# Two-layer trunk: attention, SSD, linear recurrence, routed experts, final norm

A Trainium2 kernel in Tile, and a series of changes to it. Each change is traced through the code, then its result is given.

The kernel runs two layers, each with three branches (attention, an SSD recurrence, a gated linear recurrence) that are merged and projected, followed by a routed expert stage with a fallback block for overflow. Weights stream from HBM through `Ring` into tiles of one `page` tag with 42 slots, and `Job.prepare` splits those of the jobs other than `ada`, `lru` and `dt` into a high and a low `F32R` part for `mm3`. Shorter-lived tiles share the `half` tag of 11 slots, and matmul results go through eight PSUM tiles in two tags. `Pages.live` is a count kept by the Python code to bound prefetch; the slots themselves are released by the last access of each tile. Semaphores come from tracked reads and writes of tiles, and generator threads in `Side` interleave branch work with the weight products.

## The inputs

The reference program's inputs, by name, type and shape:

~~~text
x: float32 [1, 256, 1024]
c: float32 [1, 1024]
positions: int32 [1, 256]
ada_w: float32 [2, 1024, 6144]
ada_b: float32 [2, 6144]
norm1_g: float32 [2, 1024]
norm2_g: float32 [2, 1024]
w_in: float32 [2, 1024, 16416]
ssd_conv_w: float32 [2, 4, 4096]
ssd_conv_b: float32 [2, 4096]
ssd_dt_bias: float32 [2, 32]
ssd_a_log: float32 [2, 32]
ssd_d: float32 [2, 32]
ssd_norm_g: float32 [2, 2048]
lru_conv_w: float32 [2, 4, 1280]
lru_conv_b: float32 [2, 1280]
lru_w_r: float32 [2, 16, 80, 80]
lru_b_r: float32 [2, 1280]
lru_w_i: float32 [2, 16, 80, 80]
lru_b_i: float32 [2, 1280]
lru_lambda: float32 [2, 1280]
w_br_attn: float32 [2, 512, 1024]
w_br_ssd: float32 [2, 2048, 1024]
w_br_lru: float32 [2, 1280, 1024]
w_out: float32 [2, 1024, 1024]
router_wg: float32 [2, 1024, 4]
router_bg: float32 [2, 4]
router_we: float32 [2, 1024, 4, 8]
router_be: float32 [2, 4, 8]
exp_w_gate: float32 [2, 32, 1024, 512]
exp_w_up: float32 [2, 32, 1024, 512]
exp_w_down: float32 [2, 32, 512, 1024]
final_g: float32 [1024]
~~~

## The kernel

This version passes the check below. Parts that the changes do not touch are left out, as marked.

~~~python
import math
from collections import deque
from contextlib import ExitStack, nullcontext
import numpy as np
import concourse.bass as bass
import concourse.tile as tile
from concourse import mybir
F32 = mybir.dt.float32
F32R = mybir.dt.float32r
I32 = mybir.dt.int32
AF = mybir.ActivationFunctionType
OP = mybir.AluOpType
AX = mybir.AxisListType
DEPTH = 2
EPS = 1e-6
NEG = -1e30
CAP = 64
N_PAGES, N_HALF = 42, 11
DENSE, BRANCH, OUT, MOE = (4, 8), (99, 9), (99, 4), (99, 0)
IF_AT, MOE_IF, MOE_CLAIM, MOE_LAST = 8, 6, 7, 3
LEAD, OUT_LEAD = 4, 3
Q0, K0, V0, Z0, X0, DT0, LG0, LX0, MG0 = 0, 1536, 3072, 4608, 6656, 10752, 10784, 12064, 13344
def _chunks():
    ch = []
    def put(kind, i, c0, n=512):
        ch.append((kind, i, [(c0, c0 + n)]))
    b0, c0 = X0 + 2048, X0 + 3072
    for s in range(2):
        put("B", s, b0 + 512 * s)
        put("C", s, c0 + 512 * s)
        put("X", 2 * s, X0 + 1024 * s)
        put("X", 2 * s + 1, X0 + 1024 * s + 512)
        for i in (2 * s, 2 * s + 1):
            put("z", i, Z0 + 512 * i)
    for g in range(3):
        put("v", g, V0 + 512 * g)
    for hp in range(4):
        for kind, base in (("q", Q0), ("k", K0)):
            ch.append((kind, hp, [(base + (8 * g + 2 * hp + j) * 64 + 32 * e, base + (8 * g + 2 * hp + j) * 64 + 32 * e + 32)
                                  for e in range(2) for g in range(3) for j in range(2)]))
    for n in range(2):
        put("m", (n, 1), MG0 + 1024 + 512 * n)
    put("lx", 0, LX0)
    put("lx", 1, LX0 + 512)
    ch.append(("lxg", 0, [(LX0 + 1024, LX0 + 1280), (LG0, LG0 + 256)]))
    put("lg", 0, LG0 + 256)
    put("lg", 1, LG0 + 768)
    for b in (0, 2):
        for n in range(2):
            put("m", (n, b), MG0 + 1024 * b + 512 * n)
    return ch
CHUNKS = _chunks()
CHUNK_W = [sum(hi - lo for lo, hi in pieces) for _, _, pieces in CHUNKS]
CHUNK_AT = [1024 * sum(CHUNK_W[:i]) for i in range(len(CHUNKS) + 1)]
def _straddles(i):
    return 0 < i < 10 and (128 * i) % 80 != 0
LRU_B = [0]
for _i in range(10):
    LRU_B.append(LRU_B[-1] + (4 if _straddles(_i) else 2))
_COLS = {}
_nc = 0
# ... lines 62 to 65 left out
NCOL = _nc
MODC = _COLS["cw"][0]
_CONST = {}
def _consts():
    i = np.arange(128)
    parts = []
    def put(name, a):
        off = sum(p.shape[1] for p in parts)
        _CONST[name] = (off, off + a.shape[1])
        parts.append(np.ascontiguousarray(a, dtype=np.float32))
    le = (i[:, None] <= i[None, :]).astype(np.float32)
    put("ident", np.eye(128))
    put("le", le)
    put("ones", np.ones((128, 1)))
    put("gt", 1.0 - le)
    put("sel", i[:, None] % 32 == 0)
    put("fold", i[:, None] % 32 == np.arange(32)[None, :])
    put("freq", np.broadcast_to((np.float32(10000.0) ** (-np.arange(32, dtype=np.float32) / np.float32(32)))[None],
                                (128, 32)))
    put("slot", np.broadcast_to(np.arange(1, CAP + 1, dtype=np.float32)[None], (128, CAP)))
    put("w4", np.broadcast_to(np.arange(4, 0, -1, dtype=np.float32)[None], (128, 4)))
    put("w8", np.broadcast_to(np.arange(8, 0, -1, dtype=np.float32)[None], (128, 8)))
    masks = []
    for dil, win in ((1, 128), (4, 512), (16, 2048)):
        d = 128 + i[:, None] - np.arange(256)[None, :]
        masks.append(np.where((d >= 0) & (d <= win) & (d % dil == 0), 0.0, NEG))
    put("mask", np.concatenate(masks, axis=1))
    return np.concatenate(parts, axis=1)
CONSTS = _consts()
EARLY = _CONST["mask"][0]
def bc(ap, shape):
    return ap.to_broadcast(shape)
class Pages:
    def __init__(self, pool, n):
        self.pool, self.n, self.live, self.on_free = pool, n, 0, None
    def get(self, shape, dtype, name):
        assert self.live < self.n, name
        self.live += 1
        return self.pool.tile(shape, dtype, name=name, tag="page")
    def free(self, n=1):
        self.live -= n
        if self.on_free:
            self.on_free()
class Ring:
    def __init__(self, nc, pages, loads):
        self.nc, self.pages, self.loads = nc, pages, deque(loads)
        self.ready = deque()
        self.reserve = 0
        self.ahead = 8
        pages.on_free = self.pump
        self.on = False
    def start(self):
        self.on = True
        self.pump()
    def pump(self):
        while self.on and self.loads and len(self.ready) < self.ahead and self.pages.live < self.pages.n - self.reserve:
            self.issue()
    def issue(self):
        shape, src = self.loads.popleft()
        t = self.pages.get(shape, F32, "w")
        self.last = self.nc.sync.dma_start(t, src).ins
        self.ready.append(t)
    def take(self):
        if not self.ready:
            self.issue()
        t = self.ready.popleft()
        self.pump()
        return t
class Side:
    def __init__(self):
        self.clock, self.threads = 0, []
    def add(self, gen):
        self.threads.append([self.clock, gen])
# ... lines 139 to 150 left out
    def drain(self, keep=0):
        while len(self.threads) > keep:
            self.tick(99)
def trunk(tc, a, out):
    nc = tc.nc
    ctx = ExitStack()
    with ctx:
        cpool = ctx.enter_context(tc.tile_pool(name="const", bufs=1))
        small = ctx.enter_context(tc.tile_pool(name="small", bufs=1))
        ppool = ctx.enter_context(tc.tile_pool(name="pages", bufs=N_PAGES))
        psum = ctx.enter_context(tc.tile_pool(name="ps", bufs=1, space=bass.MemoryType.PSUM))
        Trunk(tc, nc, a, out, cpool, small, ppool, psum).run()
class Trunk:
    def __init__(self, tc, nc, a, out, cpool, small, ppool, psum):
        self.tc, self.nc, self.a, self.out = tc, nc, a, out
        self.cpool, self.small, self.psum = cpool, small, psum
        self.pages = Pages(ppool, N_PAGES)
        self.side = Side()
        self.table_op = None
    def const(self, name):
        lo, hi = _CONST[name]
        return self.cn[:, lo:hi]
    def col(self, l, name):
        lo, hi = _COLS[name]
        if lo < MODC:
            return self.modc[:, l, lo:hi]
        assert l == self.cols_of
        return self.cols[:, lo - MODC:hi - MODC]
    def k(self, shape, name, bufs=2, dtype=F32):
        return self.small.tile(shape, dtype, name=name, tag=name, bufs=bufs)
    def half(self, shape, name, dtype=F32):
        return self.small.tile(shape, dtype, name=name, tag="half", bufs=N_HALF)
    def warm(self, f, after):
        t = self.k([128, 1], "warm", 1)
        self.act(t, after, f, scale=0.0)
    def pm(self):
        t = self.psum.tile([128, 512], F32, name="pm", tag="pm", bufs=4)
        return t
    def ps(self):
        t = self.psum.tile([128, 512], F32, name="pside", tag="pside", bufs=4)
        return t
    def after(self, ins):
        return self.tc.issue_after(ins) if ins else nullcontext()
    def mm(self, o, l, r, start=True, stop=True):
        return self.nc.tensor.matmul(o, l, r, start=start, stop=stop, skip_group_check=True)
    def mm3(self, o, lh, ll, rh, rl, start, stop):
        self.mm(o, lh, rh, start, False)
        self.mm(o, lh, rl, False, False)
        self.mm(o, ll, rh, False, stop)
    def tr(self, o, i):
        self.nc.tensor.transpose(o, i, self.ident)
    def act(self, o, i, f, chain=False, **kw):
        if not chain and f in (AF.Copy, AF.Identity, AF.Square):
            self.nc.scalar.activation(out=o, in_=i, func=f, **kw)
            return
        with self.after(self.table_op):
            self.table_op = self.nc.scalar.activation(out=o, in_=i, func=f, **kw).ins
    def copy(self, o, i):
        self.nc.scalar.activation(out=o, in_=i, func=AF.Copy)
    def tt(self, o, x, y, op):
        self.nc.vector.tensor_tensor(out=o, in0=x, in1=y, op=op)
    def ts(self, o, x, s1, op0, s2=None, op1=None):
        if op1 is None:
            self.nc.vector.tensor_scalar(o, x, s1, None, op0=op0)
        else:
            self.nc.vector.tensor_scalar(o, x, s1, s2, op0=op0, op1=op1)
    def stt(self, o, x, s, y, op0, op1):
        self.nc.vector.scalar_tensor_tensor(out=o, in0=x, scalar=s, in1=y, op0=op0, op1=op1)
    def rmax(self, o, x):
        self.nc.vector.tensor_reduce(out=o, in_=x, axis=AX.X, op=OP.max)
    def rsum(self, o, x):
        self.nc.vector.tensor_reduce(out=o, in_=x, axis=AX.X, op=OP.add)
    def split_act(self, hi, lo, src):
        self.copy(hi, src)
        self.tt(lo, src, hi.bitcast(F32), OP.subtract)
    def run(self):
        nc, a = self.nc, self.a
        self.cn = self.cpool.tile([128, CONSTS.shape[1]], F32, name="cn")
        self.modc = self.cpool.tile([128, DEPTH, MODC], F32, name="modc")
        self.x = [self.pages.get([128, 1024], F32, f"x{b}") for b in range(2)]
        cT = self.cpool.tile([128, 8], F32, name="cT")
        pos = self.cpool.tile([128, 2], I32, name="pos")
        nc.scalar.dma_start(cT, a["c"])
        for b in range(2):
            nc.scalar.dma_start(self.x[b], a["x"][b * 128:(b + 1) * 128])
        nc.scalar.dma_start(self.modc, a["modc"])
        nc.scalar.dma_start(self.cn[:, 0:EARLY], a["consts"][:, 0:EARLY])
        nc.gpsimd.dma_start(pos, a["positions"])
        self.load_cols(0)
        self.ident = self.const("ident")
        self.eps = self.cpool.tile([128, 1], F32, name="eps")
        nc.vector.memset(self.eps, EPS)
        self.ler = self.cpool.tile([128, 128], F32R, name="ler")
        self.oner = self.cpool.tile([128, 1], F32R, name="oner")
        self.gtr = self.cpool.tile([128, 128], F32R, name="gtr")
        self.acol = [self.cpool.tile([128, 32], F32, name=f"acol{l}") for l in range(DEPTH)]
        ca = self.k([128, 8], "ca", 1)
        self.act(ca, cT, AF.Silu)
        self.c32 = self.cpool.tile([128, 8, 32], F32, name="c32")
# ... lines 250 to 260 left out
        with self.after(self.ring.last):
            nc.sync.dma_start(self.cn[:, EARLY:], a["consts"][:, EARLY:])
        self.pos_in = pos
        for l in range(DEPTH):
            self.layer(l, jobs[l])
        self.final()
    def load_cols(self, l):
        self.cols = self.k([128, NCOL - MODC], "cols", 1)
        self.rows = self.k([128, 100], "rows", 1)
        self.nc.gpsimd.dma_start(self.cols, self.a["cols"][l])
        self.nc.gpsimd.dma_start(self.rows, self.a["rows"][l])
        self.cols_of = l
    def rope_tables(self, pos):
        nc = self.nc
        pf = self.k([128, 2], "pf", 1)
        nc.vector.tensor_copy(pf, pos)
        self.cos = self.cpool.tile([128, 2, 32], F32, name="cos")
        self.sin = self.cpool.tile([128, 2, 32], F32, name="sin")
        self.nsin = self.cpool.tile([128, 2, 32], F32, name="nsin")
        t = self.half([128, 2, 2, 32], "ang")
        ang, kk = t[:, 0], t[:, 1]
        for b in range(2):
            self.ts(ang[:, b], self.const("freq"), pf[:, b:b + 1], OP.mult)
        big = 12582912.0
        self.ts(kk, ang, 1.0 / (2 * math.pi), OP.mult, big, OP.add)
        self.ts(kk, kk, big, OP.subtract)
        c1 = 6.28125
        c2 = 0.0019350051879882812
        c3 = 2 * math.pi - c1 - c2
        for c in (c1, c2, c3):
            self.stt(ang, kk, -c, ang, OP.mult, OP.add)
        self.ts(ang, ang, math.pi - 1e-6, OP.min, -(math.pi - 1e-6), OP.max)
        self.act(self.sin, ang, AF.Sin)
        self.stt(kk, ang, -1.0, ang, OP.mult, OP.max)
        self.ts(kk, kk, -1.0, OP.mult, math.pi / 2, OP.add)
        self.act(self.cos, kk, AF.Sin)
        self.ts(self.nsin, self.sin, -1.0, OP.mult)
    def ada_job(self, l, n, kind, i):
        return Job(self, "ada", [([128, 2, 512], self.a["ada_w"][l, n, q]) for q in range(4)], (l, n, kind, i))
    def gate_page(self, l, i):
        g = self.gate[l, i] = self.pages.get([128, 1024], F32, "gate")
        src = self.a["ada_b"][l:l + 1, (2 + 3 * i) * 1024:(3 + 3 * i) * 1024]
        self.nc.gpsimd.dma_start(g, bass.AP(tensor=src.tensor, offset=src.offset, ap=[[0, 128], [1, 1024]]))
    def spread(self, p, row, start=True):
        self.mm(p, self.const("le")[0:1], row, start, True)
    def ada_finish(self, job):
# ... lines 307 to 328 left out
    def rstd(self, o, ss, n):
        self.act(o, ss, AF.Sqrt, scale=1.0 / n, bias=self.eps)
        self.nc.vector.reciprocal(o, o)
    def square(self, b, n, ss, junk):
        self.act(junk, self.x[b][:, 512 * n:512 * n + 512], AF.Square, accum_out=ss[:, n:n + 1])
        if n == 0:
            self.ts(ss[:, 0:1], ss[:, 0:1], 1.0 / 1024, OP.mult, EPS, OP.add)
    def rms(self, ss):
        r = self.k([128, 1], "rs", 4)
        self.act(r, ss[:, 1:2], AF.Sqrt, scale=1.0 / 1024, bias=ss[:, 0:1])
        self.nc.vector.reciprocal(r, r)
        return r
    def norm(self, b, junk):
        ss = self.k([128, 2], "ss", 4)
        for n in range(2):
            self.square(b, n, ss, junk[:, 512 * n:512 * n + 512])
        return self.rms(ss)
    def dense_claim(self):
        self.hT, self.hh, self.hl = [[self.pages.get([128, 4, 256], d, n) for h in range(2)]
                                     for n, d in (("hT", F32), ("hh", F32R), ("hl", F32R))]
    def dense_norm(self, l):
        self.dg = []
        for b in range(2):
            d = self.half([128, 128], "dg")
            self.ts(d, self.ident, self.norm(b, self.hh[b].rearrange("p k t -> p (k t)")), OP.mult)
            self.dg.append(d)
    def dense_x(self, h):
        for kp in (2 * h, 2 * h + 1):
            p = self.ps().rearrange("p (k t) -> p k t", k=2)
            for k in range(2):
                kc = 2 * kp + k
                for b in range(2):
                    self.mm(p[:, k, b * 128:(b + 1) * 128], self.x[b][:, kc * 128:(kc + 1) * 128], self.dg[b])
            self.dense_xT[kp] = p
    def dense_T(self, l, h):
        for i in range(2):
            s = slice(2 * i, 2 * i + 2)
            self.modulate(l, 0, 2 * h + i, self.dense_xT[2 * h + i])
            self.split_act(self.hh[h][:, s], self.hl[h][:, s], self.hT[h][:, s])
            self.prepare_to(2 * h + i + 1 if l else i + 1)
        self.pages.free()
# ... lines 370 to 379 left out
    def x_T(self, kp, xn):
        p = self.ps().rearrange("p (k t) -> p k t", k=2)
        for k in range(2):
            kc = 2 * kp + k
            for b in range(2):
                self.tr(p[:, k, b * 128:(b + 1) * 128], xn[b][:, kc * 128:(kc + 1) * 128])
        return p
# ... lines 387 to 410 left out
    def layer_jobs(self, l):
# ... lines 412 to 445 left out
        B, C, X = ([(j, q) for q in range(4)] for j in (main[0], main[1], main[2]))
# ... lines 447 to 463 left out
    def layer(self, l, phases):
# ... lines 465 to 467 left out
        if l == 0:
            self.gate = {}
            E = mybir.EngineType
# ... lines 471 to 483 left out
    def begin(self, jobs, lead=LEAD):
        self.seq, self.split_to = jobs, 0
        self.prepare_to(lead)
    def prepare_to(self, n):
        while self.split_to < min(n, len(self.seq)):
            j, q = self.seq[self.split_to]
            if q is not None:
                j.prepare(q)
            self.split_to += 1
# ... lines 493 to 530 left out
    def layer_start(self, l):
        self.xbc, self.yT, self.merged, self.rot = {}, {}, {}, {}
        self.lx, self.lg, self.vt = {}, {}, {}
        self.attn_left = 4
        self.ssd_done, self.rz = 0, None
        self.dt = None
    def dt_start(self, l, bank):
        t = self.half([128, 256], "dtT")
        self.copy(t, bank[:, 0:256])
        self.side.add(self.dt_part(l, t))
# ... lines 541 to 569 left out
    def chunk_done(self, job):
        l, kind, i = job.arg
        B = job.banks
# ... lines 573 to 622 left out
    def conv(self, o, src, w, b):
        self.act(o, src, AF.Identity, scale=w[:, 3:4], bias=b)
        for s in (1, 2, 3):
            self.stt(o[:, s:], src[:, :256 - s], w[:, 3 - s:4 - s], o[:, s:], OP.mult, OP.add)
# ... lines 627 to 635 left out
    def attn_pair(self, l, hp):
        yield 1
        T = {}
        for kind in "qk":
            T[kind] = self.pages.get([128, 3, 256], F32, kind + "T")
            rot = self.rot.pop((kind, hp))
            for b in range(2):
                p = self.ps()
                for g in range(3):
                    self.tr(p[:, g * 128:(g + 1) * 128], rot[b][:, 2 * g:2 * g + 2].rearrange("p j e f -> p (j e f)"))
                self.copy(T[kind][:, :, b * 128:(b + 1) * 128], p[:, 0:384].rearrange("p (g t) -> p g t", g=3))
        q, k = T["q"], T["k"]
        yield 1
        Pa = self.pages.get([128, 2, 384], F32, "Pa")
        Pb = [self.pages.get([128, 768], F32, "Pb") for j in range(2)]
        mx = self.k([128, 2, 2], "mx", 3)
        den = self.k([128, 2, 2], "den", 3)
        sl = [slice(64 * j, 64 * j + 64) for j in range(2)]
        pb = [self.ps(), self.ps()]
# ... lines 655 to 661 left out
        for gs in ((0, 1), (2,)):
            pb = [self.ps(), self.ps()]
            n, lo = 256 * len(gs), 256 * gs[0]
            for i, g in enumerate(gs):
                for j in range(2):
                    self.mm(pb[j][:, 256 * i:256 * i + 256], q[sl[j], g, 128:256], k[sl[j], g])
            for j in range(2):
                self.stt(Pb[j][:, lo:lo + n], pb[j][:, 0:n], 0.125, self.const("mask")[:, lo:lo + n], OP.mult, OP.add)
        self.pages.free(2)
        for j in range(2):
            self.rmax(mx[:, 1, j:j + 1], Pb[j])
        self.ts(mx, mx, -1.0, OP.mult)
        yield 1
        P = [[Pa[:, j], Pb[j]] for j in range(2)]
        for j in range(2):
            for b in range(2):
                self.act(P[j][b], P[j][b], AF.Exp, bias=mx[:, b, j:j + 1], accum_out=den[:, b, j:j + 1])
        self.nc.vector.reciprocal(den, den)
        for j in range(2):
            for b in range(2):
                self.act(P[j][b], P[j][b], AF.Copy, scale=den[:, b, j:j + 1])
        yield 3
        if 0 not in self.rot:
            self.rot[0] = (self.pages.get([128, 4, 256], F32R, "yah"), self.pages.get([128, 4, 256], F32R, "yal"))
        py = self.ps()
        for g in range(3):
            t = self.pages.get([128, 2, 384], F32, "PT")
            for j in range(2):
                p = self.ps()
                self.tr(p[:, 0:128], Pa[:, j, g * 128:(g + 1) * 128])
                for c in range(2):
                    self.tr(p[:, 128 + 128 * c:256 + 128 * c], Pb[j][:, g * 256 + c * 128:g * 256 + c * 128 + 128])
                self.copy(t[:, j], p[:, 0:384])
            v = self.vt[g]
            for c, o, s in ((0, py[:, 0:256], slice(0, 256)), (1, py[:, 128:256], slice(256, 384))):
                for j in range(2):
                    h = 2 * hp + j
                    self.mm(o[64 * j:64 * j + 64], v[:, c, 64 * h:64 * h + 64], t[:, j, s], g == 0 and c == 0, g == 2 and c == 1)
            self.pages.free()
        self.pages.free(3)
        hi, lo = self.rot[0]
        self.split_act(hi[:, hp], lo[:, hp], py[:, 0:256])
        self.attn_left -= 1
        if not self.attn_left:
            self.pages.free(3)
            self.yT[0] = ([hi], [lo])
    def ssd_groups(self, l, groups):
        yield 1
        while self.dt is None:
            yield 1
        for g in groups:
            yield from self.ssd_group(l, g)
        self.pages.free(2)
    def ssd_group(self, l, g):
        Bt = self.xbc["B", g // 4][:, g % 4]
        Ct = self.xbc["C", g // 4][:, g % 4]
        X = self.xbc["X", g // 2]
# ... lines 719 to 721 left out
        R = []
# ... lines 723 to 726 left out
        L = self.pages.get([128, 2, 4, 128], F32, "L")
        D = self.pages.get([128, 1024], F32, "D")
        self.nc.vector.memset(L[:, 0, 0, 0:1], 0.0)
        self.nc.vector.memset(D[:, 0:1], 0.0)
        cb = self.half([128, 3, 128], "cb")
        self.nc.vector.memset(cb[:, 0, 0:1], 0.0)
        pcb, pxt = self.ps(), self.ps()
        self.mm(pcb[:, 0:256], Bt[:, 0:128], Ct)
# ... lines 735 to 739 left out
        self.tt(cb[:, 0::2], pc[:, 0::2], bc(self.const("le")[:, None, :], [128, 2, 128]), OP.mult)
        self.copy(cb[:, 1], pc[:, 1])
        for c in range(2):
            p = self.ps()
            for i in range(2):
                self.mm(p, self.gtr, R[c][:, i].rearrange("p h l -> p (h l)"), i == 0, i == 1)
            self.act(L[:, c], p.rearrange("p (h l) -> p h l", h=4), AF.Exp)
        self.pages.free(2)
        xd = D[:, 0:512].rearrange("p (c h d) -> p c h d", c=2, h=4)
        x0 = D[:, 512:768].rearrange("p (h d) -> p h d", h=4)
        E = D[:, 768:1024].rearrange("p (j t) -> p j t", j=2)
# ... lines 751 to 773 left out
        self.tt(xt, xt, E, OP.add)
        self.pages.free(2)
        self.ssd_done += 1
    def gate_z(self, l, i, z):
        while self.ssd_done < 2 * i + 2:
            yield 1
        y = self.xbc["X", i]
        self.act(z, z, AF.Silu)
        self.tt(y, y, z, OP.mult)
        self.act(z, y, AF.Square)
        hi = self.pages.get([128, 4, 256], F32R, "yzh")
        lo = self.pages.get([128, 4, 256], F32R, "yzl")
        for t in range(4):
            c = self.col(l, "sn")[:, 4 * i + t:4 * i + t + 1]
            self.act(hi[:, t], y[:, t], AF.Copy, scale=c)
            self.stt(lo[:, t], y[:, t], c, hi[:, t].bitcast(F32), OP.mult, OP.subtract)
        if i == 0:
            self.tt(self.zsum, z[:, 0:2], z[:, 2:4], OP.add)
        else:
            for h in range(2):
                self.tt(self.zsum, self.zsum, z[:, 2 * h:2 * h + 2], OP.add)
        self.pages.free(2)
        hs, ls = self.zT
        hs.append(hi)
        ls.append(lo)
        if i == 3:
            self.yT[1] = self.zT
            yield 5
            rz = self.k([128, 2], "rz", 2)
            p = self.ps()
            for b in range(2):
                for t in range(2):
                    self.mm(p[:, b:b + 1], self.zsum[:, t, b * 128:(b + 1) * 128], self.const("ones"), t == 0, t == 1)
            self.rstd(rz, p[:, 0:2], 2048)
            self.rz = rz
    def third(self, u, name, dtype=F32):
        return self.pages.get([128, 4, 256], dtype, name) if u < 2 else self.half([128, 2, 256], name, dtype)
    def lru_gates(self, l, part, w):
        if part == 0:
            self.lr, self.li, self.lt = [[self.third(u, n) for u in range(3)] for n in ("lr", "li", "lt")]
            self.lp = {}
        def x(i):
            return self.lx[i // 4][:, i % 4]
        def done(i):
            p = self.lp.pop(i)
            r, ig = self.lr[i // 4][:, i % 4], self.li[i // 4][:, i % 4]
            self.act(r, p[:, 0], AF.Sigmoid, bias=self.col(l, "lbr")[:, i:i + 1])
            self.act(ig, p[:, 1], AF.Sigmoid, bias=self.col(l, "lbi")[:, i:i + 1])
            self.act(self.lt[i // 4][:, i % 4], r, AF.Tanh, scale=self.k8[:, 0, i:i + 1])
            self.tt(ig, ig, x(i), OP.mult)
        for i in (2 * part, 2 * part + 1):
# ... lines 825 to 829 left out
            if off:
                for g in range(2):
                    wo = w[:, b0 + 2 * g + 1]
                    self.mm(p[0:64, g], wo[:, 0:64], x(i - 1), False, True)
                    self.mm(self.lp[i - 1][64:128, g], wo[:, 64:128], x(i), False, True)
            if i:
                done(i - 1)
        if i == 9:
            done(9)
            self.pages.free(2)
            self.side.add(self.lru(l))
    def lru(self, l):
        sizes = [4, 4, 2]
        rp, ip, tp = self.lr, self.li, self.lt
        for u in range(3):
            for t in range(sizes[u]):
                i = 4 * u + t
                self.act(rp[u][:, t], rp[u][:, t], AF.Exp, scale=self.k8[:, 1, i:i + 1])
            sq = self.third(u, "lsq")
            self.act(sq, rp[u], AF.Square)
            self.stt(tp[u], sq, 1.0, tp[u], OP.add, OP.mult)
            if u < 2:
                self.pages.free()
            yield 1
        for u in range(3):
            self.act(tp[u], tp[u], AF.Sqrt)
        yield 1
        for u in range(3):
            self.tt(ip[u], ip[u], tp[u], OP.mult)
        yield 1
        his, los = [], []
        for u in range(3):
            for t in range(sizes[u]):
                self.nc.vector.tensor_tensor_scan(tp[u][:, t], rp[u][:, t], ip[u][:, t], 0.0, OP.mult, OP.add)
            self.tt(tp[u], tp[u], self.lg[u], OP.mult)
            yield 1
            hi, lo = self.third(u, "ylh", F32R), self.third(u, "yll", F32R)
            self.copy(hi, tp[u])
            yield 1
            self.tt(lo, tp[u], hi.bitcast(F32), OP.subtract)
            his.append(hi)
            los.append(lo)
            if u < 2:
                self.pages.free(4)
        self.yT[2] = (his, los)
    def wait(self, b):
        while b not in self.yT:
            self.side.tick(99)
        return self.yT[b]
    def branch_done(self, job):
        l, n, b = job.arg
        B = job.banks
        while self.rz is None:
            self.side.tick(99)
        if n not in self.merged:
            self.merged[n] = self.pages.get([128, 2, 512], F32, "mg")
        mg = self.merged[n]
        for t in range(2):
            if b == 1:
                self.stt(mg[:, t], B[t], self.rz[:, t:t + 1], self.sg[:, t], OP.mult, OP.mult)
            else:
                self.tt(self.sg[:, t], B[t], self.sg[:, t], OP.mult)
                self.tt(mg[:, t], mg[:, t], self.sg[:, t], OP.add)
        self.pages.free()
        if n == 1:
            self.pages.free(2 * min(len(self.yT[b][0]), 2 if b == 2 else 4))
        if b == 2:
            hi = self.pages.get([128, 4, 256], F32R, "mgh")
            lo = self.pages.get([128, 4, 256], F32R, "mgl")
            for u in range(2):
                p = self.ps()
                for t in range(2):
                    for bb in range(2):
                        kc = 2 * u + t
                        self.tr(p[:, t * 256 + bb * 128:t * 256 + bb * 128 + 128], mg[:, bb, kc * 128:(kc + 1) * 128])
                p3 = p.rearrange("p (t f) -> p t f", t=2)
                self.split_act(hi[:, 2 * u:2 * u + 2], lo[:, 2 * u:2 * u + 2], p3)
            self.pages.free()
            self.yT[3 + n] = ([hi], [lo])
            if n == 1:
                self.warm(AF.Sqrt, mg[:, 1, 0:1])
                self.pages.free(4)
    def out_half(self, job, n):
        g = self.gate[job.arg[0], 0]
        sl = slice(512 * n, 512 * n + 512)
        for b in range(2):
# ... lines 916 to 920 left out
        for b in range(2):
            self.square(b, n, self.ss[b], self.half([128, 512], "sq"))
        self.logits(n)
    def out_done(self, job):
        self.out_half(job, 1)
        self.pages.free(5)
    def expert_loads(self, l):
        a, out = self.a, []
        for i in range(16):
            for w, nq in (("exp_g", 4), ("exp_u", 4), ("exp_d", 4)):
                for q in range(nq):
                    for e in (2 * i, 2 * i + 1):
                        out.append(([128, 2, 512], a[w][l, e, q]))
        return out
    def route(self, l, r):
        nc = self.nc
        R = self.half([128, 8, 64], "route")
# ... lines 938 to 964 left out
        def experts():
            yield from first_max(o1, le, m1, self.const("w8"), 8, 8)
            self.stt(lx, o1, -3e38, le, OP.mult, OP.add)
            yield
            yield from first_max(o2, lx, m2, self.const("w8"), 8, 8)
        def groups():
            yield from first_max(oh, gl, m, self.const("w4"), 2, 4)
            self.tt(eg, gl, bc(m, [128, 2, 4]), OP.subtract)
            yield
            self.act(eg, eg, AF.Exp)
            yield
            self.rsum(pg, eg)
            yield
# ... lines 978 to 983 left out
        A = self.k([128, 2, 4, 8], "rA", 1, F32R)
# ... lines 985 to 1012 left out
        def rest():
            self.stt(self.wo, self.pos, float(CAP) + 0.5, W, OP.is_gt, OP.mult)
            self.rmax(mf, p3[:, 0:32])
            nc.vector.tensor_copy(self.most, mf)
        return rest
    def moe(self, l):
# ... lines 1019 to 1031 left out
        def gather(j):
            S = self.half([128, 2, 4, 64], "S", F32R)
# ... lines 1034 to 1050 left out
        def ways_back(j):
# ... lines 1052 to 1056 left out
            ST = self.half([128, 2, 2, 128], "ST", F32R)
# ... lines 1058 to 1085 left out
        def turn(av):
            p = self.ps()
            for k in range(4):
                self.tr(p[:, k * 128:(k + 1) * 128], av[:, k * 128:(k + 1) * 128])
            aT = self.half([128, 4, 128], "eaT")
            self.copy(aT.rearrange("p k s -> p (k s)"), p)
            return aT
        def down_part(i, aT, last=False):
            yh, yl = ye
            ws = st[i // 2][2][:, i % 2:i % 2 + 1]
            for n in range(2):
                p = self.pm()
                for q in range(2):
                    wa, wb = ring.take(), ring.take()
                    for k in range(2):
                        kc = 2 * q + k
                        for e, wt in ((0, wa), (1, wb)):
                            self.mm(p[64 * e:64 * e + 64], aT[:, kc, 64 * e:64 * e + 64], wt[:, k], kc == 0, kc == 3)
                    pages.free(2)
                sl = slice(512 * n, 512 * n + 512)
                yt = self.half([128, 512], "yt")
                self.stt(yt, p, ws, g2[:, sl], OP.mult, OP.mult)
                self.split_act(yh[:, sl], yl[:, sl], yt)
                if last:
                    combine(i, n)
        def combine(i, n):
            ST = st[i // 2][1]
            sl = slice(512 * n, 512 * n + 512)
            for b in range(2):
                p = self.ps()
                self.mm(p, ST[:, i % 2, b], ye[0][:, sl], True, False)
                self.mm(p, ST[:, i % 2, b], ye[1][:, sl], False, True)
                self.tt(self.x[b][:, sl], self.x[b][:, sl], p, OP.add)
        xe = [pages.get([128, 4, 256], F32, "xe") for h in range(2)]
# ... lines 1120 to 1124 left out
        for i in range(16):
# ... lines 1126 to 1143 left out
            elif i + 1 < 16:
                gather(i // 2 + 1)
            if i == 14 and l + 1 == DEPTH:
                self.final_gain()
            if i == 14 and l + 1 < DEPTH:
                self.dense_claim()
            if i == 14:
                ring.reserve = MOE_LAST
            if i == 2 and l + 1 < DEPTH:
                self.load_cols(l + 1)
            down_part(i, aT, i == 15)
            if i == 15 and l + 1 < DEPTH:
                self.begin(self.jobs[l + 1][-1], 2)
        pages.free(9)
    def overflow(self, l):
        nc, tc, a = self.nc, self.tc, self.a
        flag = nc.values_load(self.most[0:1, 0:1], min_val=0, max_val=256)
        with tc.If(flag > CAP):
            hT = self.hT = [self.pages.get([128, 4, 256], F32, "hT") for h in range(2)]
            ow = [self.pages.get([128, 2, 512], F32, "ow") for q in range(4)]
            for kp in range(4):
                p = self.ps().rearrange("p (k t) -> p k t", k=2)
                for k in range(2):
                    fs = slice((2 * kp + k) * 128, (2 * kp + k) * 128 + 128)
                    for b in range(2):
                        for i, part in enumerate((self.xnh, self.xnl)):
                            self.mm(p[:, k, b * 128:(b + 1) * 128], part[b][:, fs].bitcast(F32), self.ident, i == 0, i == 1)
                self.modulate(l, 1, kp, p)
            with tc.For_i(0, 32, 1) as e:
                self.table_op = None
                pw = {}
                for w in ("exp_g", "exp_u"):
                    pw[w] = [self.pm(), self.pm()]
                    for q in range(4):
                        t = ow[q]
                        nc.sync.dma_start(t, a[w][l, bass.ds(e, 1), q].rearrange("o p k n -> (o p) k n"))
                        for k in range(2):
                            kc = 2 * q + k
                            for b in range(2):
                                self.mm(pw[w][b], hT[kc // 4][:, kc % 4, b * 128:(b + 1) * 128], t[:, k], kc == 0, kc == 7)
                aT = []
                for b in range(2):
                    av = self.half([128, 512], "oa")
                    self.act(av, pw["exp_g"][b], AF.Silu)
                    self.tt(av, av, pw["exp_u"][b], OP.mult)
                    p = self.ps()
                    for k in range(4):
                        self.tr(p[:, k * 128:(k + 1) * 128], av[:, k * 128:(k + 1) * 128])
                    t = self.half([128, 4, 128], "oaT")
                    self.copy(t.rearrange("p k s -> p (k s)"), p)
                    aT.append(t)
                for n in range(2):
                    pd = [self.pm(), self.pm()]
                    for q in range(2):
                        t = ow[2 * n + q]
                        nc.sync.dma_start(t, a["exp_d"][l, bass.ds(e, 1), 2 * n + q].rearrange("o p k n -> (o p) k n"))
                        for k in range(2):
                            kc = 2 * q + k
                            for b in range(2):
                                self.mm(pd[b], aT[b][:, kc], t[:, k], kc == 0, kc == 3)
                    sl = slice(512 * n, 512 * n + 512)
                    for b in range(2):
                        t = self.half([128, 512], "oy")
                        self.tt(t, pd[b], self.gate[l, 1][:, sl], OP.mult)
                        self.stt(self.x[b][:, sl], t, self.wo[:, b, bass.ds(e, 1)], self.x[b][:, sl], OP.mult, OP.add)
            self.pages.free(6)
    def final_gain(self):
        fg = self.fg = self.pages.get([128, 1024], F32, "fg")
        self.nc.gpsimd.dma_start(fg[0:1], self.a["final_g"])
        for n in range(2):
            p, sl = self.ps(), slice(512 * n, 512 * n + 512)
            self.spread(p, fg[0:1, sl])
            self.copy(fg[:, sl], p)
    def final(self):
        nc, fg = self.nc, self.fg
        for b in range(2):
            o = self.pages.get([128, 1024], F32, "o")
            r = self.norm(b, o)
            for n in range(2):
                sl = slice(512 * n, 512 * n + 512)
                self.stt(o[:, sl], self.x[b][:, sl], r, fg[:, sl], OP.mult, OP.mult)
                nc.sync.dma_start(self.out[b * 128:(b + 1) * 128, sl], o[:, sl])
class Job:
    def __init__(self, T, kind, loads, arg, width=512):
        self.T, self.kind, self.loads, self.arg, self.width = T, kind, loads, arg, width
        self.hl = {}
    def prepare(self, q):
        T = self.T
        w = T.ring.take()
        if self.kind in ("ada", "lru", "dt"):
            self.hl[q] = w
            return
        shape = self.loads[q][0]
        hi = T.pages.get(shape, F32R, "wh")
        lo = T.pages.get(shape, F32R, "wl")
        T.copy(hi, w)
        T.tt(lo, w, hi.bitcast(F32), OP.subtract)
        T.pages.free()
        self.hl[q] = (hi, lo)
    def product(self, q):
        T, nq = self.T, len(self.loads)
        if self.kind == "lru":
            T.lru_gates(self.arg[0], q, self.hl.pop(q))
            T.pages.free()
            return
        if self.kind == "ada":
            if q == 0:
                self.banks = [T.ps() if self.arg[0] == T.l == 0 and self.arg[2] == "c" and self.arg[3] < 16 else T.pm()]
            p, w = self.banks[0], self.hl[q]
            for k in range(2):
                kc = 2 * q + k
                r, j = divmod(kc, 4)
                T.mm(p[32 * j:32 * j + 32], T.c32[:, kc], w[:, k], r == 0, r == 1)
            T.pages.free()
            return
        if self.kind == "dt":
            p, w = T.ps(), self.hl.pop(q)
            for kc in range(8):
                r, j = divmod(kc, 4)
                for i, h in enumerate((T.hh, T.hl)):
                    T.mm(p[32 * j:32 * j + 32, 0:256], w[:, kc], h[kc // 4][:, kc % 4].bitcast(F32), r + i == 0, r + i == 2)
            T.pages.free()
            T.dt_start(self.arg[0], p)
            return
        hi, lo = self.hl.pop(q)
        if self.kind == "feat":
            if q == 0:
                self.banks = [T.ps(), T.ps()] if self.arg == (0, "X", 0) else [T.pm(), T.pm()]
            for t in range(4):
                o = self.banks[t // 2][:, (t % 2) * 256:(t % 2) * 256 + 256]
                for k in range(2):
                    kc = 2 * q + k
                    hh, hl = T.hh[kc // 4][:, kc % 4], T.hl[kc // 4][:, kc % 4]
                    ts = slice(t * 128, t * 128 + 128)
                    T.mm3(o, hi[:, k, ts], lo[:, k, ts], hh, hl, kc == 0 and t % 2 == 0, kc == 7)
        elif self.kind == "out":
            if q == 0:
                self.banks = []
            if q in (0, 2):
                self.banks += [T.pm() if q == 0 else T.ps() for _ in range(2)]
            h, n, k0 = q // 4, (q // 2) % 2, q % 2
            yh, yl = T.wait(3 + h)
            for b in range(2):
                bs = slice(b * 128, b * 128 + 128)
                for k in range(2):
                    kc = 2 * k0 + k
                    T.mm3(self.banks[2 * n + b], yh[0][:, kc, bs], yl[0][:, kc, bs], hi[:, k], lo[:, k],
                          h == 0 and kc == 0, h == 1 and kc == 3)
            if q == 6:
                T.out_half(self, 0)
        else:
            if q == 0:
                self.banks = [T.pm(), T.pm()]
            for b in range(2):
                bs = slice(b * 128, b * 128 + 128)
                for k in range(2):
# ... lines 1300 to 1302 left out
                    else:
                        yh, yl = T.wait(self.arg[2])
                    T.mm3(self.banks[b][:, 0:self.width], yh[kc // 4][:, kc % 4, bs], yl[kc // 4][:, kc % 4, bs], hi[:, k], lo[:, k],
                          kc == 0, kc == 2 * nq - 1)
        T.pages.free(2)
    def finish(self):
        T = self.T
        if self.kind in ("lru", "dt"):
            return
        {"ada": T.ada_finish, "tok": T.chunk_done, "feat": T.chunk_done, "branch": T.branch_done,
         "out": T.out_done}[self.kind](self)
def _tiles(w, rows, n):
    lead = w.shape[:-2]
    k = len(lead)
    w = w.reshape(lead + (rows // 256, 2, 128, n, 512))
    return np.ascontiguousarray(w.transpose(tuple(range(k)) + (k + 3, k, k + 2, k + 1, k + 4)))
def lay_out(inp):
    L = DEPTH
    f = {k: np.asarray(v) for k, v in inp.items()}
    def cols(v):
        return v.reshape(L, -1, 128).transpose(0, 2, 1)
# ... lines 1324 to 1372 left out
def kernel(**inputs):
# ... lines 1374 to 1377 left out
    for name, arr in lay_out(inputs).items():
        arrays[f"in_{name}_dram"] = arr
        args[name] = nc.dram_tensor(f"in_{name}_dram", arr.shape, mybir.dt.from_np(arr.dtype), kind="ExternalInput").ap()
    out = nc.dram_tensor("out_0_dram", (256, 1024), F32, kind="ExternalOutput").ap()
# ... lines 1382 to 1386 left out
~~~

## The check

Each version is built for the chip and then run in the instruction-level simulator with its race detector on. The run must end, and the outputs must be finite and agree with the reference within bounds. A version can fail by a data race (a PSUM bank conflict among them), a semaphore race, a deadlock, NaN or inf, wrong values, a read of memory that it has not written, or a refusal by the build. The simulator fills memory that was never written with NaN and refuses most reads of bytes that still belong to an earlier tile. Tile gives a tile its slot at its first write; tiles of one tag take their slots in the order in which the code first writes them, while other ready work may be reordered; a deadlock over slots is found when the kernel is built.

## Change 1, to the kernel above

~~~diff
--- before.py
+++ after.py
@@ -15,7 +15,7 @@
 EPS = 1e-6
 NEG = -1e30
 CAP = 64
-N_PAGES, N_HALF = 42, 11
+N_PAGES, N_HALF = 42, 10
 DENSE, BRANCH, OUT, MOE = (4, 8), (99, 9), (99, 4), (99, 0)
 IF_AT, MOE_IF, MOE_CLAIM, MOE_LAST = 8, 6, 7, 3
 LEAD, OUT_LEAD = 4, 3
@@ -38,14 +38,12 @@
         for kind, base in (("q", Q0), ("k", K0)):
             ch.append((kind, hp, [(base + (8 * g + 2 * hp + j) * 64 + 32 * e, base + (8 * g + 2 * hp + j) * 64 + 32 * e + 32)
                                   for e in range(2) for g in range(3) for j in range(2)]))
-    for n in range(2):
-        put("m", (n, 1), MG0 + 1024 + 512 * n)
     put("lx", 0, LX0)
     put("lx", 1, LX0 + 512)
     ch.append(("lxg", 0, [(LX0 + 1024, LX0 + 1280), (LG0, LG0 + 256)]))
     put("lg", 0, LG0 + 256)
     put("lg", 1, LG0 + 768)
-    for b in (0, 2):
+    for b in (1, 0, 2):
         for n in range(2):
             put("m", (n, b), MG0 + 1024 * b + 512 * n)
     return ch
@@ -166,6 +164,8 @@
         self.cpool, self.small, self.psum = cpool, small, psum
         self.pages = Pages(ppool, N_PAGES)
         self.side = Side()
+        self.nsplit = 0
+        self.on_pool = False
         self.table_op = None
     def const(self, name):
         lo, hi = _CONST[name]
@@ -679,7 +679,7 @@
         self.nc.vector.reciprocal(den, den)
         for j in range(2):
             for b in range(2):
-                self.act(P[j][b], P[j][b], AF.Copy, scale=den[:, b, j:j + 1])
+                self.ts(P[j][b], P[j][b], den[:, b, j:j + 1], OP.mult)
         yield 3
         if 0 not in self.rot:
             self.rot[0] = (self.pages.get([128, 4, 256], F32R, "yah"), self.pages.get([128, 4, 256], F32R, "yal"))
@@ -691,7 +691,10 @@
                 self.tr(p[:, 0:128], Pa[:, j, g * 128:(g + 1) * 128])
                 for c in range(2):
                     self.tr(p[:, 128 + 128 * c:256 + 128 * c], Pb[j][:, g * 256 + c * 128:g * 256 + c * 128 + 128])
-                self.copy(t[:, j], p[:, 0:384])
+                if j:
+                    self.copy(t[:, j], p[:, 0:384])
+                else:
+                    self.nc.vector.tensor_copy(t[:, j], p[:, 0:384])
             v = self.vt[g]
             for c, o, s in ((0, py[:, 0:256], slice(0, 256)), (1, py[:, 128:256], slice(256, 384))):
                 for j in range(2):
@@ -788,10 +791,10 @@
             self.act(hi[:, t], y[:, t], AF.Copy, scale=c)
             self.stt(lo[:, t], y[:, t], c, hi[:, t].bitcast(F32), OP.mult, OP.subtract)
         if i == 0:
-            self.tt(self.zsum, z[:, 0:2], z[:, 2:4], OP.add)
+            self.nc.gpsimd.tensor_tensor(out=self.zsum, in0=z[:, 0:2], in1=z[:, 2:4], op=OP.add)
         else:
             for h in range(2):
-                self.tt(self.zsum, self.zsum, z[:, 2 * h:2 * h + 2], OP.add)
+                self.nc.gpsimd.tensor_tensor(out=self.zsum, in0=self.zsum, in1=z[:, 2 * h:2 * h + 2], op=OP.add)
         self.pages.free(2)
         hs, ls = self.zT
         hs.append(hi)
@@ -850,7 +853,7 @@
             self.stt(tp[u], sq, 1.0, tp[u], OP.add, OP.mult)
             if u < 2:
                 self.pages.free()
-            yield 1
+            yield 2
         for u in range(3):
             self.act(tp[u], tp[u], AF.Sqrt)
         yield 1
@@ -861,6 +864,8 @@
         for u in range(3):
             for t in range(sizes[u]):
                 self.nc.vector.tensor_tensor_scan(tp[u][:, t], rp[u][:, t], ip[u][:, t], 0.0, OP.mult, OP.add)
+                if t % 2:
+                    yield 1
             self.tt(tp[u], tp[u], self.lg[u], OP.mult)
             yield 1
             hi, lo = self.third(u, "ylh", F32R), self.third(u, "yll", F32R)
@@ -871,6 +876,7 @@
             los.append(lo)
             if u < 2:
                 self.pages.free(4)
+            yield 1
         self.yT[2] = (his, los)
     def wait(self, b):
         while b not in self.yT:
@@ -892,7 +898,7 @@
                 self.tt(mg[:, t], mg[:, t], self.sg[:, t], OP.add)
         self.pages.free()
         if n == 1:
-            self.pages.free(2 * min(len(self.yT[b][0]), 2 if b == 2 else 4))
+            self.pages.free(2 * len(self.yT[b][0]))
         if b == 2:
             hi = self.pages.get([128, 4, 256], F32R, "mgh")
             lo = self.pages.get([128, 4, 256], F32R, "mgl")
@@ -1153,7 +1159,9 @@
                 self.load_cols(l + 1)
             down_part(i, aT, i == 15)
             if i == 15 and l + 1 < DEPTH:
+                self.on_pool = True
                 self.begin(self.jobs[l + 1][-1], 2)
+                self.on_pool = False
         pages.free(9)
     def overflow(self, l):
         nc, tc, a = self.nc, self.tc, self.a
@@ -1237,7 +1245,9 @@
         hi = T.pages.get(shape, F32R, "wh")
         lo = T.pages.get(shape, F32R, "wl")
         T.copy(hi, w)
-        T.tt(lo, w, hi.bitcast(F32), OP.subtract)
+        T.nsplit += 1
+        eng = T.nc.gpsimd if T.nsplit % 2 == 0 or T.on_pool else T.nc.vector
+        eng.tensor_tensor(out=lo, in0=w, in1=hi.bitcast(F32), op=OP.subtract)
         T.pages.free()
         self.hl[q] = (hi, lo)
     def product(self, q):
~~~

The change cuts the half buffers to ten, moves the branch 1 chunks after the lg chunks, shifts some work between engines, adds yields in lru, and makes branch_done free twice len(self.yT[b][0]) pages. Two things are to be checked: whether the half tiles that lru_gates and lru hold fit in ten slots, and whether branch_done frees exactly the pages that self.yT[2] took.

`third` returns a page for `u < 2` and a half tile for the last `u`. There `lru_gates` and `lru` take `lr`, `li`, `lt`, `lsq`, `ylh` and `yll`. These six fit in ten slots.

Entries 0 and 1 of each list in `self.yT[2]` are pages: two `ylh` and two `yll`, four in all. `self.pages.free(2 * len(self.yT[b][0]))` subtracts 2 * 3 = 6. After the branches of layer 0, `live` stands two below the slots held, and `pump` loads two pages too many.

`overflow` opens `with tc.If(flag > CAP):`, whose body takes six pages, two `hT` and four `ow`, the 6 of `MOE_IF`. A ring stopped at a count of 42 - 6 = 36 has 38 slots held; four are free. The block is one unit and starts only with room for its body. The expert pages are read by matmuls after it, and those wait for the block. Its eight half tiles also exceed ten less `route`, `S` and `ST`.

Verdict: it deadlocks.

Result: the version deadlocked.

~~~text
DeadlockException: Deadlock detected!
Tile hT_7779 (needed by I-7778, BassTileConditionalBlock from kernel.py::1169) is waiting for a slot of tag 'page' of pool 'pages' (bufs=42); only 38 of that tag's slots are held (by gate_2514, w_7507, w_7558, w_7560, w_7566, w_7568, w_7579, w_7581, w_7587, w_7589, w_7612, w_7614, w_7621, w_7623, w_7629, w_7631, w_7637, w_7639, w_7645, w_7647, w_7727, w_7729, w_7735, w_7737, w_7748, w_7750, w_7756, w_7758, x0_69, x1_70, xe_6402, xe_6403, xnh_6058, xnh_6059, xnl_6060, xnl_6061, yeh_6404, yel_6405), but this control-flow block can't start until as many are free as its body uses.
If the tiles on a line above must be live at the same time, raise bufs= for their tag or give some of them another tag.
  line 1392, in kernel: with tile.TileContext(nc) as tc:
~~~

## Change 2, to the kernel above

~~~diff
--- before.py
+++ after.py
@@ -45,7 +45,7 @@
     ch.append(("lxg", 0, [(LX0 + 1024, LX0 + 1280), (LG0, LG0 + 256)]))
     put("lg", 0, LG0 + 256)
     put("lg", 1, LG0 + 768)
-    for b in (0, 2):
+    for b in (1, 0, 2):
         for n in range(2):
             put("m", (n, b), MG0 + 1024 * b + 512 * n)
     return ch
@@ -166,6 +166,8 @@
         self.cpool, self.small, self.psum = cpool, small, psum
         self.pages = Pages(ppool, N_PAGES)
         self.side = Side()
+        self.nsplit = 0
+        self.on_pool = False
         self.table_op = None
     def const(self, name):
         lo, hi = _CONST[name]
@@ -679,7 +681,7 @@
         self.nc.vector.reciprocal(den, den)
         for j in range(2):
             for b in range(2):
-                self.act(P[j][b], P[j][b], AF.Copy, scale=den[:, b, j:j + 1])
+                self.ts(P[j][b], P[j][b], den[:, b, j:j + 1], OP.mult)
         yield 3
         if 0 not in self.rot:
             self.rot[0] = (self.pages.get([128, 4, 256], F32R, "yah"), self.pages.get([128, 4, 256], F32R, "yal"))
@@ -691,7 +693,10 @@
                 self.tr(p[:, 0:128], Pa[:, j, g * 128:(g + 1) * 128])
                 for c in range(2):
                     self.tr(p[:, 128 + 128 * c:256 + 128 * c], Pb[j][:, g * 256 + c * 128:g * 256 + c * 128 + 128])
-                self.copy(t[:, j], p[:, 0:384])
+                if j:
+                    self.copy(t[:, j], p[:, 0:384])
+                else:
+                    self.nc.vector.tensor_copy(t[:, j], p[:, 0:384])
             v = self.vt[g]
             for c, o, s in ((0, py[:, 0:256], slice(0, 256)), (1, py[:, 128:256], slice(256, 384))):
                 for j in range(2):
@@ -788,10 +793,10 @@
             self.act(hi[:, t], y[:, t], AF.Copy, scale=c)
             self.stt(lo[:, t], y[:, t], c, hi[:, t].bitcast(F32), OP.mult, OP.subtract)
         if i == 0:
-            self.tt(self.zsum, z[:, 0:2], z[:, 2:4], OP.add)
+            self.nc.gpsimd.tensor_tensor(out=self.zsum, in0=z[:, 0:2], in1=z[:, 2:4], op=OP.add)
         else:
             for h in range(2):
-                self.tt(self.zsum, self.zsum, z[:, 2 * h:2 * h + 2], OP.add)
+                self.nc.gpsimd.tensor_tensor(out=self.zsum, in0=self.zsum, in1=z[:, 2 * h:2 * h + 2], op=OP.add)
         self.pages.free(2)
         hs, ls = self.zT
         hs.append(hi)
@@ -845,12 +850,11 @@
             for t in range(sizes[u]):
                 i = 4 * u + t
                 self.act(rp[u][:, t], rp[u][:, t], AF.Exp, scale=self.k8[:, 1, i:i + 1])
-            sq = self.third(u, "lsq")
+            sq = self.pages.get([128, 4, 256], F32, "lsq")[:, 0:sizes[u]]
             self.act(sq, rp[u], AF.Square)
             self.stt(tp[u], sq, 1.0, tp[u], OP.add, OP.mult)
-            if u < 2:
-                self.pages.free()
-            yield 1
+            self.pages.free()
+            yield 2
         for u in range(3):
             self.act(tp[u], tp[u], AF.Sqrt)
         yield 1
@@ -861,9 +865,11 @@
         for u in range(3):
             for t in range(sizes[u]):
                 self.nc.vector.tensor_tensor_scan(tp[u][:, t], rp[u][:, t], ip[u][:, t], 0.0, OP.mult, OP.add)
+                if t % 2:
+                    yield 1
             self.tt(tp[u], tp[u], self.lg[u], OP.mult)
             yield 1
-            hi, lo = self.third(u, "ylh", F32R), self.third(u, "yll", F32R)
+            hi, lo = [self.pages.get([128, 4, 256], F32R, n)[:, 0:sizes[u]] for n in ("ylh", "yll")]
             self.copy(hi, tp[u])
             yield 1
             self.tt(lo, tp[u], hi.bitcast(F32), OP.subtract)
@@ -871,6 +877,7 @@
             los.append(lo)
             if u < 2:
                 self.pages.free(4)
+            yield 1
         self.yT[2] = (his, los)
     def wait(self, b):
         while b not in self.yT:
@@ -892,7 +899,7 @@
                 self.tt(mg[:, t], mg[:, t], self.sg[:, t], OP.add)
         self.pages.free()
         if n == 1:
-            self.pages.free(2 * min(len(self.yT[b][0]), 2 if b == 2 else 4))
+            self.pages.free(2 * len(self.yT[b][0]))
         if b == 2:
             hi = self.pages.get([128, 4, 256], F32R, "mgh")
             lo = self.pages.get([128, 4, 256], F32R, "mgl")
@@ -1153,7 +1160,9 @@
                 self.load_cols(l + 1)
             down_part(i, aT, i == 15)
             if i == 15 and l + 1 < DEPTH:
+                self.on_pool = True
                 self.begin(self.jobs[l + 1][-1], 2)
+                self.on_pool = False
         pages.free(9)
     def overflow(self, l):
         nc, tc, a = self.nc, self.tc, self.a
@@ -1237,7 +1246,9 @@
         hi = T.pages.get(shape, F32R, "wh")
         lo = T.pages.get(shape, F32R, "wl")
         T.copy(hi, w)
-        T.tt(lo, w, hi.bitcast(F32), OP.subtract)
+        T.nsplit += 1
+        eng = T.nc.gpsimd if T.nsplit % 2 == 0 or T.on_pool else T.nc.vector
+        eng.tensor_tensor(out=lo, in0=w, in1=hi.bitcast(F32), op=OP.subtract)
         T.pages.free()
         self.hl[q] = (hi, lo)
     def product(self, q):
~~~

The change puts branch 1 into the last loop of _chunks beside the existing entries, takes lsq, ylh and yll from the pages, frees by len(self.yT[b][0]), and moves some work between engines. Two things are to be checked: whether CHUNKS gives each (n, b) branch to branch_done exactly once, and whether the pages that lru takes for self.yT[2] equal those freed.

`put("m", (n, 1), MG0 + 1024 + 512 * n)` still runs for both `n`, and `for b in (1, 0, 2):` adds the same two entries again. `CHUNKS` has eight `m` entries for six pairs, so `branch_done` meets `b == 1` twice for each `n`. `self.yT[1]` holds two lists of four, eight pages; `self.pages.free(2 * len(self.yT[b][0]))` at `n == 1` runs twice and subtracts 16.

For `self.yT[2]` the count agrees: three `ylh` and three `yll` are taken, 2 * 3 freed, and each `lsq` has its own free.

`live` is now eight below the slots held, so a ring limit of 42 less the reserve means 50 less the reserve in slots. The reserves of `OUT` and `MOE`, 4 and 0, are under eight, so prefetched expert `w` pages fill the tag. `xnh` then waits for a slot. The `w` pages are released by expert matmuls, which need `xe`. `xe` has the same tag and is first written after `xnh`, so it waits behind it, and the circle closes.

Verdict: it deadlocks.

Result: the version deadlocked.

~~~text
DeadlockException: Deadlock detected!
Tile xnh_6520 (needed by I-6797, InstActivation from kernel.py::209) is waiting for a slot of tag 'page' of pool 'pages' (bufs=42); all of that tag's slots are held by gate_2514, w_6295, w_6313, w_6331, w_6351, w_6357, w_6407, w_6425, w_6445, w_6482, w_6500, w_6518, w_6538, w_6540, w_6542, w_6548, w_6550, w_6552, w_6554, w_6556, w_6558, w_6560, w_6580, w_6582, w_6584, w_6602, w_6622, w_6640, w_6658, w_6672, w_6674, w_6727, w_6729, w_6743, w_6745, w_6781, w_6783, w_6785, w_6787, w_6789, x0_69, x1_70.
If the tiles on a line above must be live at the same time, raise bufs= for their tag or give some of them another tag.
  line 1393, in kernel: with tile.TileContext(nc) as tc:
~~~

## Change 3, to the kernel above

~~~diff
--- before.py
+++ after.py
@@ -1237,7 +1237,8 @@
         hi = T.pages.get(shape, F32R, "wh")
         lo = T.pages.get(shape, F32R, "wl")
         T.copy(hi, w)
-        T.tt(lo, w, hi.bitcast(F32), OP.subtract)
+        eng = T.nc.gpsimd if q % 2 and self.kind == "feat" and self.arg[1] in ("B", "C", "X") else T.nc.vector
+        eng.tensor_tensor(out=lo, in0=w, in1=hi.bitcast(F32), op=OP.subtract)
         T.pages.free()
         self.hl[q] = (hi, lo)
     def product(self, q):
~~~

The change moves the subtraction that forms lo in Job.prepare to nc.gpsimd for odd q of the B, C and X feature jobs. Two things are to be checked: whether w, hi and lo all lie in SBUF with types the GpSimd subtraction handles as VectorE does, and whether the mm3 reads of lo and the reuse of the page of w wait for that engine.

`Pages` hands out tiles of `ppool`, opened without a `space`, so `w`, `hi` and `lo` lie in SBUF. The Trainium skill, page "GPSIMD Engine Reference", bars that engine from PSUM and says its ordinary elementwise path computes in fp32. The subtraction has the operands it had on VectorE: `w`, `hi.bitcast(F32)` and the `F32R` output `lo`, one element against one. `chunk_done` unpacks `l, kind, i = job.arg`, so `self.arg[1]` is the chunk kind, and it is read only once `self.kind == "feat"` holds.

For odd `q` of these jobs, `T.copy(hi, w)` on ScalarE writes `hi`, GpSimd reads it and writes `lo`, and `T.mm3` reads `lo`. Each is a tracked read after write across engines and gets a semaphore wait on the producer. `T.pages.free()` lowers a count, which may let `pump` issue the next load, and releases no slot. The slot of `w` is released after all its accessors, the ScalarE copy and the GpSimd subtraction, so the next load into it waits for both. The page counts stay at three, then two.

Verdict: it passes the check.

Result: the version passed the check.
